# A change to a kernel

A Trainium2 kernel in raw Bass. Each change is traced through the code before it is run; then its result is given, and at the end why.

## The inputs

From the reference program:

~~~python
D_MODEL = 1024
BATCH = 1
SEQ = 128
DEPTH = 2
DEC_BATCH = 1
DEC_SEQ = 512
PAST_LEN = 128
GRID_W = 64
CHUNK = 128
N_MIXERS = 2
N_A = (DEPTH + 1) // 2
N_B = DEPTH // 2
A_HEADS = 4
A_DV = D_MODEL // A_HEADS
A_DK = A_DV // 2
A_IN = 2 * A_HEADS * A_DK + 2 * A_HEADS * A_DV + 4 * A_HEADS
A_FBIAS_LO = 3.0
A_FBIAS_HI = 6.0
B_HEADS = 8
B_DK = D_MODEL // B_HEADS
B_DV = 2 * D_MODEL // B_HEADS
B_IN = 2 * B_HEADS * B_DK + 2 * B_HEADS * B_DV
B_DECAY_BASE = 5.0
ROPE_BASE = 10000.0
D_FF = ((8 * D_MODEL // 3 + 127) // 128) * 128
CONV_W = 3
EPS = 1e-6
kernel_name = 'hybrid_mlstm_retention_diffusion_step'
F32 = jnp.float32
_drawn_inputs = setup_inputs
def setup_inputs(seed: int = 0) -> dict:
    key = jax.random.key(seed)
    ks = jax.random.split(key, 32)
    nrm = lambda k, shape, s: jax.random.normal(k, shape, F32) * s
    f_bias = jnp.linspace(A_FBIAS_LO, A_FBIAS_HI, A_HEADS, dtype=F32)
    b_gate = nrm(ks[10], (N_A, 4, A_HEADS), 0.1)
    b_gate = b_gate.at[:, 1].add(f_bias).at[:, 3].add(f_bias)
    decay = B_DECAY_BASE + jnp.arange(B_HEADS, dtype=F32) + nrm(ks[14], (N_B, 2, B_HEADS), 0.1)
    return {
        'x_prompt': nrm(ks[0], (BATCH, SEQ, D_MODEL), 1.0),
        'x_sample': nrm(ks[1], (DEC_BATCH, DEC_SEQ, D_MODEL), 1.0),
        'state_mlstm_C': nrm(ks[2], (DEC_BATCH, N_A, 2, A_HEADS, A_DK, A_DV), 0.5),
        'state_mlstm_n': nrm(ks[3], (DEC_BATCH, N_A, 2, A_HEADS, A_DK), 0.5),
        'state_mlstm_m': nrm(ks[4], (DEC_BATCH, N_A, 2, A_HEADS), 1.0),
        'state_ret_S': nrm(ks[5], (DEC_BATCH, N_B, 2, B_HEADS, B_DK, B_DV), 1.0),
        'c': nrm(ks[6], (DEC_BATCH, D_MODEL), 1.0),
        'c_ctx': nrm(ks[7], (D_MODEL,), 1.0),
        'norm_gain': 1.0 + nrm(ks[8], (DEPTH, 4, D_MODEL), 0.02),
        'ada_w': nrm(ks[9], (DEPTH, D_MODEL, 6 * D_MODEL), 0.5 * D_MODEL ** -0.5),
        'ada_b': nrm(ks[11], (DEPTH, 6 * D_MODEL), 0.1),
        'ml_w_in': nrm(ks[12], (N_A, D_MODEL, A_IN), D_MODEL ** -0.5),
        'ml_b_gate': b_gate,
        'ml_norm': 1.0 + nrm(ks[13], (N_A, A_HEADS, A_DV), 0.02),
        'ml_w_out': nrm(ks[15], (N_A, A_HEADS * A_DV, D_MODEL), (A_HEADS * A_DV) ** -0.5),
        'ret_w_in': nrm(ks[16], (N_B, D_MODEL, B_IN), D_MODEL ** -0.5),
        'ret_decay': decay,
        'ret_norm': 1.0 + nrm(ks[17], (N_B, B_HEADS, B_DV), 0.02),
        'ret_w_out': nrm(ks[18], (N_B, B_HEADS * B_DV, D_MODEL), (B_HEADS * B_DV) ** -0.5),
        'ffn_w_up': nrm(ks[19], (DEPTH, D_MODEL, 2 * D_FF), D_MODEL ** -0.5),
        'ffn_conv': nrm(ks[20], (DEPTH, CONV_W, 2 * D_FF), 0.5),
        'ffn_conv_b': nrm(ks[21], (DEPTH, 2 * D_FF), 0.02),
        'ffn_w_down': nrm(ks[22], (DEPTH, D_FF, D_MODEL), D_FF ** -0.5),
    }
def setup_inputs(seed=0):
    import zlib
    import numpy as np
    out = dict(_drawn_inputs(seed))
    spreads = {}
    factors = {'ml_norm': 7.803, 'ret_norm': 8.0, 'ffn_conv_b': 4.188}
    for name, (base, spread) in spreads.items():
        noise = np.random.default_rng([zlib.crc32(name.encode()), seed]).standard_normal(out[name].shape)
        drawn = base * np.exp(spread * noise) if base else spread * noise
        out[name] = __import__('jax').numpy.asarray(drawn.astype(out[name].dtype))
    for name, factor in factors.items():
        out[name] = (out[name] * factor).astype(out[name].dtype)
    return out
~~~

## The kernel

This version passes the check below. Parts that the changes do not touch are left out, as marked.

~~~python
from contextlib import ExitStack, contextmanager
import math
import numpy as np
import concourse.bass as bass
from concourse import mybir
F32 = mybir.dt.float32
F32R = mybir.dt.float32r
ACT = mybir.ActivationFunctionType
ALU = mybir.AluOpType
ds = bass.ds
P = 128
D_MODEL = 1024
# ... lines 13 to 15 left out
TOK = PROMPT + SAMPLE
HALF = TOK // 2
CH = TOK // P
# ... lines 19 to 60 left out
def hybrid_step(nc, x_prompt, x_sample, st_C, st_n, st_m, st_S, c_lat, c_ctx, norm_gain, ada_w, ada_b,
# ... lines 62 to 64 left out
    with ExitStack() as ctx:
# ... lines 66 to 202 left out
        AT = ctx.enter_context(nc.psum_tensor("AT", [P, 4, 512], F32))
# ... lines 204 to 225 left out
        early_full, early_made = [sem("early_full0"), sem("early_full1")], [sem("early_made0"), sem("early_made1")]
# ... lines 227 to 244 left out
        hn_ready, ht_full, h_ready = sem("hn_ready"), sem("ht_full"), sem("h_ready")
# ... lines 246 to 259 left out
        GROUPS = [A_HEADS // 2, B_HEADS // 2]
# ... lines 261 to 654 left out
        def _(a):
# ... lines 656 to 801 left out
            for layer in range(DEPTH):
# ... lines 803 to 910 left out
                else:
                    scn_h, stg = Tally(), Tally()
                    scn_h.n, stg.n = A_HEADS, A_HEADS
                    def ret_group(g, last, after=None, led=False):
                        evac_qkv(after=after, led=led)
                        for hh in range(2):
# ... lines 917 to 928 left out
                            elif not last:
# ... lines 930 to 938 left out
                            if last and hh == 1:
# ... lines 940 to 944 left out
                            if not last:
# ... lines 946 to 1086 left out
        def _(v):
# ... lines 1088 to 1218 left out
            for layer in range(DEPTH):
# ... lines 1220 to 1302 left out
                def head_tail(tile, hh, col, gates, from_psum, split_next, turning=(), apart=1024):
# ... lines 1304 to 1320 left out
                    for vh in range(2):
                        ins = v.scalar_tensor_tensor(
                            hT[:, tile + vh, :] if isinstance(tile, int) else
                            hT[:, ds(tile + vh, 1), :].rearrange("p a t -> p (a t)"),
                            ATf[:, vh * apart:vh * apart + TOK],
# ... lines 1326 to 1384 left out
                                                            ALU.mult, ALU.add))
                                if n < 3:
                                    link(ins)
                            ins.then_inc(st_ready, 1)
                        if hh == 0:
                            low_unit(1)
                        elif h == A_HEADS - 1:
                            low_unit(3)
                        for c in range(CH):
                            b = 2 * (c % 2)
                            v.wait_ge(o_full, CH * h + c + 1)
                            den = AT[:, b:b + 2, DV]
                            link(v.scalar_tensor_tensor(dn[:, :], den, -1.0, eqcol[:, c, h:h + 33:32], ALU.mult, ALU.max))
                            link(v.tensor_tensor(dn[:, :], den, dn[:, :], ALU.max))
                            link(v.reciprocal(dn[:, :], dn[:, :]))
                            link(v.tensor_scalar(hn[:, c, :], AT[:, b, 0:DV], dn[:, 0:1], None, ALU.mult))
                            v.scalar_tensor_tensor(hn[:, c, :], AT[:, b + 1, 0:DV], dn[:, 1:2], hn[:, c, :],
                                                   ALU.mult, ALU.add).then_inc(o_free, 1)
                            v.wait_ge(o_free, CH * h + c + 1)
                            ins = v.bn_stats(stats[:, c, :], hn[:, c, :])
                        link(ins)
                        head_tail(2 * h, hh, norm_col + 2 * h, EVACS_BEFORE_ML + 7 * (h // 2) + 6 + hh, False,
                                  hh if h < A_HEADS - 2 else None, OUT0_ORDER[0:2] if h == A_HEADS - 1 else (),
                                  TOK if h == A_HEADS - 1 else 1024)
                else:
                    scnt, dcnt, ocnt, gcount, swn = (Tally() for _ in range(5))
                    scnt.n = A_HEADS
                    dcnt.n = 2 * A_HEADS
                    ocnt.n = CH * A_HEADS
                    gcount.n = EVACS_BEFORE_RET
                    sin_n, sout_n = Tally(), Tally()
                    sout_n.n = 64 * A_HEADS
                    def ret_group(g, last, first=False):
                        for s in (2, 3):
                            low_unit(s)
                        if first:
                            ret_tables()
                        v.wait_ge(swap_in, swn.add(64))
                        cos = rope[:, 0:SAMPLE].unsqueeze(1).to_broadcast([P, 4, SAMPLE])
                        sin = rope[:, SAMPLE:].unsqueeze(1).to_broadcast([P, 4, SAMPLE])
                        v.tensor_tensor(swapped[:, :, :], swapped[:, :, :], sin, ALU.mult)
                        link(v.tensor_tensor(qk[:, :, PROMPT:TOK], qk[:, :, PROMPT:TOK], cos, ALU.mult))
                        v.tensor_tensor(qk[:, :, PROMPT:TOK], qk[:, :, PROMPT:TOK], swapped[:, :, :],
                                        ALU.add).then_inc(rope_ready, 1)
                        low_unit(0)
                        for hh in range(2):
                            head = g * 2 + hh
                            hd.add()
                            if first and hh == 0:
                                ret_diagonal()
                            v.wait_ge(score_full, scnt.add())
                            v.tensor_tensor(Pm[:, :, :], chunks(0), Dm[:, ds(head, 1), :].to_broadcast([P, CH, P]),
                                            ALU.mult).then_inc(p_ready, 1)
                            v.wait_ge(ds_full, dcnt.add())
                            v.wait_ge(ret_state_in, sin_n.add(32))
                            v.wait_ge(state_out, sout_n.now())
                            sout_n.add(32)
                            for d in range(2):
                                ins = v.tensor_copy(Sout[:, d, :], ATf[:, d * 1024:d * 1024 + DV])
                            ins.then_inc(out_staged, 1)
                            for n in range(1, 4):
                                for d in range(2):
                                    at = d * 1024 + n * DV
                                    ins = v.scalar_tensor_tensor(Sst[:, d, n, :], Sst[:, d, n - 1, :],
                                                                 cdcol[:, d, ds(head, 1)],
                                                                 ATf[:, at:at + DV], ALU.mult, ALU.add)
                                if n < 3:
                                    link(ins)
                            ins.then_inc(st_ready, 1)
                            if hh == 0:
                                low_unit(1)
                            elif last:
                                for k in range(4):
                                    low_h(k)
                                low_unit(3)
                                for k in range(4, 8):
                                    low_h(k)
                            v.wait_ge(o_full, ocnt.add())
                            for c in range(CH):
                                ins = v.bn_stats(stats[:, c, :], ATf[:, c * DV:(c + 1) * DV])
# ... lines 1465 to 1471 stand in the diff
                              h1=(highs[1], 3)) as g:
                        ret_group(g + 1, False)
                    ret_group(GROUPS[1] - 1, True)
                    pjn.add(14 * GROUPS[1] - 2)
                    for s in range(SLOTS):
                        outs[s].add(GROUPS[1] * (4, 4, CH, 1)[s])
                if layer == 0:
                    for k in OUT0_ORDER[2:]:
                        low_h(k)
                    for u in range(2):
                        v.wait_ge(h_split[u], highs[u].add())
                        v.tensor_tensor(turn_low[u][:, :], turn[u][:, :], OUT0_HIGH[u].bitcast(F32), ALU.subtract
                                        ).then_inc(l_split[u], 1)
                    v.wait_ge(row_in, ROWS_IN[0])
                    for c in range(CH):
                        v.wait_ge(run_done, CH + c + 1)
                        post_of_bank(0, 0, c, FIRST_BANKS[0][c])
                    for s in range(2):
                        low_lead(s, w_high[s], w_low[s])
                    v.wait_ge(x_back, 16 * CH)
                    for kind, c in END_STEPS:
                        end_step(0, kind, c, FIRST_BANKS[1])
                        if (kind, c) == ("u", 2):
                            modulate(P_OUT)
                            pre_factor(1, 0)
                            v.tensor_copy(wait_here[:, :], eps[:, :]).then_inc(factor_ready, 1)
                else:
                    for k in range(10, 2 * B_HEADS):
                        low_h(k)
                    for u in range(OUT1_UNITS - 2):
                        if u == 3:
                            modulate(P_TURN)
                            v.wait_ge(row_out, 160)
                            pre_factor(1, 1)
                            post_factor(1, 1)
                            v.tensor_copy(wait_here[:, :], eps[:, :]).then_inc(factor_ready, 2)
                            v.wait_ge(row_in, ROWS_IN[1] + 64)
                            for c in range(CH):
                                v.wait_ge(run_done, RUNS_AT[2] + CH * u + c + 1)
                                post_of_bank(2, 0, c, OUT_BANKS[0][c])
                        low_out1(u + 2)
                        if u >= 4:
                            low_lead(u - 4, lead_high_ret[u - 4], w_low[u - 4])
                    v.wait_ge(x_back, 16 * (CH + 1))
                    v.wait_ge(row_in, ROWS_IN[2])
                    for kind, c in END_STEPS:
                        end_step(2, kind, c, OUT_BANKS[1])
                def taps(t, b, led=False, early=False):
                    if led:
                        src, done = AT[:, 2 * b:2 * b + 2, :], lead_taps
                    else:
                        s = pjn.n % 2
                        pjn.add()
                        src, done = PJ[:, s, :, :], pj_free[s]
                    cut = LEAD if led or early else HALF
                    v.wait_ge(conv_begun, cvn.add())
                    pieces = ((0, 0, 1, PROMPT), (0, PROMPT, (cut - PROMPT) // GRID_W, GRID_W),
                              (1, 0, (TOK - cut) // GRID_W, GRID_W))
                    for tap in (0, 2):
                        scalar = cols[:, ds(t + (COL_CONV + (layer * 3 + tap) * 2 * FT + b * FT), 1)]
                        for bank, lo, n, w in pieces:
                            z = src[:, bank, lo:lo + n * w].rearrange("p (r w) -> p r w", w=w)
                            o = conv[:, b, bank * cut + lo:bank * cut + lo + n * w].rearrange("p (r w) -> p r w", w=w)
                            o, z = (o[:, :, 1:w], z[:, :, 0:w - 1]) if tap == 0 else (o[:, :, 0:w - 1], z[:, :, 1:w])
                            ins = v.scalar_tensor_tensor(o, z, scalar, o, ALU.mult, ALU.add)
                        if tap == 0:
                            link(ins)
                    ins.then_inc(done, 1)
                    return (done, 2 * layer + b + 1) if led else (done, free[s].add())
                def up_pair(t, tile, slot, led=False, early=False, wide=UNIT):
                    taps(t, 0, led, early)
                    if early:
                        low_weights(slot)
                    v.wait_ge(*taps(t, 1, led, early))
                    v.wait_ge(gelu_ready, gen.add())
                    v.tensor_tensor(conv[:, 1, :], conv[:, 0, :], conv[:, 1, :], ALU.mult).then_inc(prod_ready, 1)
                    if not early:
                        low_weights(slot, wide)
                    v.wait_ge(acth_ready, gen.now())
                    at = ds(tile, 1)
# ... lines 1552 to 1606 left out
        def _(pe):
# ... lines 1608 to 1694 left out
            def chunk_run(high, low, of_high, of_low, k0, nk, c, bank, first, last):
                for k in range(nk):
                    at = slice(k * WIDE, (k + 1) * WIDE)
                    for n, (x, w) in enumerate(((of_high, high), (of_high, low), (of_low, high))):
                        ins = pe.matmul(bank, x[:, k0 + k, c * P:(c + 1) * P], w[:, at],
                                        start=(first and k == 0 and n == 0), stop=(last and k == nk - 1 and n == 2))
# ... lines 1701 to 1788 left out
            for layer in range(DEPTH):
# ... lines 1790 to 1819 left out
                def turn_in_gate():
# ... lines 1821 to 1823 left out
                    turn_back()
# ... lines 1825 to 1875 left out
                def turn_back(apart=1024):
                    pe.wait_ge(hn_ready, hnn.add())
                    for vh in range(2):
                        for c in range(CH):
                            at = vh * apart + c * P
                            ins = pe.transpose(ATf[:, at:at + P], hn[:, c, vh * P:(vh + 1) * P], ident)
                    ins.then_inc(ht_full, 1)
# ... lines 1883 to 1895 left out
                def out_unit(u, chunks_of, steps=()):
                    if 0 in chunks_of:
                        pe.wait_ge(l_split[u % 2], splits[u % 2].add())
                        pe.wait_ge(htl_ready, KT + u % 4 * 4 + 4)
                    for c in chunks_of:
                        if u == 4:
                            if c == 0:
                                pe.wait_ge(mod_ready, P_TURN + 1)
                            elif c >= 2:
                                pe.wait_ge(bank_read, READ_AT[2] + (3, 2, 4)[c - 2])
                                pe.wait_ge(y_squared, 20 + (3, 2, 4)[c - 2])
                        if u == 0 and c == 3:
                            pe.wait_ge(h_ready, A_HEADS + B_HEADS)
                        out_run(u, c).then_inc(run_done, 1)
                        for k in steps.get(c, ()) if steps else ():
                            early_step(TURN_N + k, P_TURN, k)
                        if u == 3 and c == 0:
                            ada_turn(P_TURN)
# ... lines 1914 to 1917 left out
                if layer == 0:
# ... lines 1919 to 1921 left out
                    for g in range(GROUPS[0]):
                        last = g == GROUPS[0] - 1
# ... lines 1924 to 1928 left out
                        for hh in range(2):
# ... lines 1930 to 1942 left out
                            in_pieces = not (hh == 1 and last)
# ... lines 1944 to 1959 left out
                                for n in range(4):
                                    c = n if d == 0 or n == 0 else CH - n
                                    ins = pe.matmul(AT[:, n, 0:DV + 1], kz[d][:, c, :], vt[:, c, hh, :], start=True, stop=True)
                                ins.then_inc(ds_full, 1)
                            if in_pieces:
                                project_piece(piece_slot, 1 - hh, range(6, KT))
                            else:
                                out_raw(2)
                            pe.wait_ge(st_ready, 2 * h + 2)
                            pe.wait_ge(qz_ready, 2 * h + 2)
                            for c in range(CH):
                                if c >= 2:
                                    pe.wait_ge(o_free, CH * h + c - 1)
                                for d in range(2):
                                    o = AT[:, 2 * (c % 2) + d, 0:DV + 1]
                                    ins = pe.matmul(o, W[:, d, c, :], vt[:, c, hh, :], start=True, stop=(c == 0))
                                    if c:
                                        ins = pe.matmul(o, qz[d][:, c - 1, :], Cst[:, d, c - 1 if d == 0 else CH - 1 - c, :],
                                                        start=False, stop=True)
                                ins.then_inc(o_full, 1)
                            if hh == 0:
                                turn_in_gate()
                            elif not last:
                                q_tile(1)
                            else:
                                out_raw(3)
                                pe.wait_ge(o_free, CH * A_HEADS - 1)
                                out_raw(4)
                            if hh == 1:
                                turn_back(TOK if last else 1024)
                else:
                    full[0].add()
                    full[1].add()
                    lead_tokens(1, lead_high_ml, ring_low, (0, P), 256)
                    hrn.n = scn.n = A_HEADS
                    stc.n, qzn.n = 2 * A_HEADS, 2 * A_HEADS
                    pe.wait_ge(ml_zero, 6)
                    def ret_group(last, led=False):
                        kv(None, led)
                        pe.wait_ge(rope_ready, ron.add())
                        for hh in range(2):
                            pe.wait_ge(h_ready, hrn.now())
                            hrn.add()
                            scores(hh)
                            gate_slot = None
                            if hh == 0:
                                gate(0)
                            elif not last:
                                gate(3)
                            else:
                                gate_slot = pj_slot()
                                project_piece(gate_slot, 1, range(0, 4), 1)
                            pe.wait_ge(p_ready, scn.add())
                            pe.wait_ge(kz_ready, scn.now())
                            for d in range(2):
                                for n in range(4):
                                    c = n if d == 0 or n == 0 else CH - n
                                    at = d * 1024 + n * DV
                                    ins = pe.matmul(ATf[:, at:at + DV], kz[d][:, c, :], vt[:, c, hh, 0:DV],
                                                    start=True, stop=True)
                            ins.then_inc(ds_full, 1)
                            if hh == 0:
                                gate(1)
                            elif not last:
                                q_tile(0)
                            else:
                                project_piece(gate_slot, 1, range(4, KT), 1)
                            pe.wait_ge(st_ready, stc.add())
                            pe.wait_ge(qz_ready, qzn.add(2))
                            for c in range(CH):
                                o = ATf[:, c * DV:(c + 1) * DV]
                                ins = pe.matmul(o, Pm[:, c, :], vt[:, c, hh, 0:DV], start=True, stop=(c == 0))
                                if c:
                                    for d in range(2):
                                        ins = pe.matmul(o, qz[d][:, c - 1, :], Sst[:, d, c - 1 if d == 0 else CH - 1 - c, :],
                                                        start=False, stop=(d == 1))
                            ins.then_inc(o_full, 1)
                            if hh == 0:
                                turn_in_gate()
                            elif not last:
# ... lines 2040 to 2048 stand in the diff
                              **per(2, 2, 1, 1)):
                        ret_group(False)
                    ret_group(True)
                if layer == 0:
                    pe.wait_ge(l_split[1], splits[1].add())
                    for half in range(2):
                        pe.wait_ge(htl_ready, 2 * half + 2)
                        for c in range(CH):
                            ins = chunk_run(w_high[1][:, half * 2 * WIDE:], ring_low[3][:, half * 2 * WIDE:], h_both[:, 0:KT, :],
                                            h_both[:, KT:, :], 4 + 2 * half, 2, c, FIRST_BANKS[0][c], False, half == 1)
                            if half == 1:
                                ins.then_inc(run_done, 1)
                    early_step(2 * KT, P_OUT, 0)
                    def run(i, c):
                        if c == 0:
                            pe.wait_ge(l_split[i], splits[i].add())
                            pe.wait_ge(htl_ready, KT)
                        if i == 0 and c != 1:
                            pe.wait_ge(bank_read, (1, 0, 3, 2, 4)[c])
                            pe.wait_ge(y_squared, (1, 0, 3, 2, 4)[c])
                        return chunk_run(OUT0_HIGH[i], turn_low[i], h_both[:, 0:KT, :], h_both[:, KT:, :], 4 * i, 4, c,
                                         FIRST_BANKS[1][c], i == 0, i == 1)
                    last_runs(0, run)
# ... lines 2072 to 2078 stand in the diff
                        out_unit(u, range(CH))
                    def run(i, c):
                        if c == 0:
                            pe.wait_ge(l_split[i], splits[i].add())
                        return out_run(6 + i, c)
                    last_runs(2, run)
                    lead_tokens(2, lead_high_ret, w_low, (0, KT * P), P)
                def down_run(part, n, c):
                    nh, k0, nk = LAST_UNITS[part][n]
                    return chunk_run(w_high[n % 2], w_low[n % 2], act_high, act_low, k0, nk, c, PART_BANKS[part][nh][c],
                                     n % 3 == 0, n % 3 == 2)
                def bank_free(part, nh, c):
                    read = READ_AT[2 * layer + 1]
                    if part == 0 and nh == 1:
                        if c == 0:
                            pe.wait_ge(pj_free[1], free[1].now())
                        elif c >= 2:
                            pe.wait_ge(bank_read, read + c - 1)
                    elif nh == 0:
                        if c == 0 and read + 10 * part > 0:
                            pe.wait_ge(bank_read, read + 10 * part)
                        elif c == CH - 1:
                            pe.wait_ge(pj_free[0], free[0].now())
                    elif c < 2:
                        pe.wait_ge(bank_read, read + 10 + 2 * c + 1)
                    elif c == 2:
                        pe.wait_ge(pj_free[1], free[1].now())
                def last_down(part):
                    assert pjn.n % 2 == 0
                    units = LAST_UNITS[part]
                    for n, (nh, k0, nk) in enumerate(units):
                        if part == 1 and n == 4:
                            break
                        pe.wait_ge(l_split[n % 2], splits[n % 2].add())
                        for c in range(CH):
                            if n % 3 == 0:
                                bank_free(part, nh, c)
                            if n < 3 and c == 0:
                                pe.wait_ge(act_ready, FT * layer + HALVES[0] * part + k0 + nk)
                            down_run(part, n, c).then_inc(run_done, 1)
                            if part == 0 and layer == 0:
                                for k in GAP_AT.get(CH * n + c, ()):
                                    if k == 0:
                                        pe.wait_ge(pj_free[0], free[0].now())
                                    early_step(GAP_N + k, P_GAP, k)
                                if n == 3 and c == 0:
                                    ada_turn(P_GAP)
                    if part == 0:
                        pe.wait_ge(bank_read, READ_AT[2 * layer + 1] + 7)
                        if layer == 0:
                            pe.wait_ge(mod_ready, P_GAP + 1)
                        return
                    def run(i, c):
                        if c == 0:
                            pe.wait_ge(l_split[i], splits[i].add())
                        return down_run(1, 4 + i, c)
                    last_runs(2 * layer + 1, run)
                for kind, turns, first in FFN:
                    out_per = 2 if kind == "up" else 1
                    def ffn_unit(j):
                        pe.wait_ge(l_split[j], splits[j].add())
                        for b in range(2):
                            s = pj_slot()
                            project_split(w_high[j], w_low[j], KT, b * KT * P, P, u_high, u_low, s).then_inc(made[j], 1)
                    if kind == "down":
                        last_down(int(first > 0))
                        continue
                    begun = int(first == 0)
                    with loop(pe, turns - begun, pjn=(pjn, 2 * out_per), f0=(free[0], out_per), f1=(free[1], out_per),
                              sp0=(splits[0], 1), sp1=(splits[1], 1)):
                        for j in range(2):
                            ffn_unit(j)
                for s in range(2):
                    full[s].add(FT + 2 * len(LAST_UNITS[0]))
_INS = ['x_prompt', 'x_sample', 'state_mlstm_C', 'state_mlstm_n', 'state_mlstm_m', 'state_ret_S', 'c', 'c_ctx',
        'norm_gain', 'ada_w', 'ada_b', 'ml_w_in', 'ml_b_gate', 'ml_norm', 'ml_w_out', 'ret_w_in', 'ret_decay',
        'ret_norm', 'ret_w_out', 'ffn_w_up', 'ffn_conv', 'ffn_conv_b', 'ffn_w_down']
_OUTS = [(1, PROMPT, D_MODEL), (1, SAMPLE, D_MODEL), (1, 1, 2, A_HEADS, DK, DV), (1, 1, 2, A_HEADS, DK),
         (1, 1, 2, A_HEADS), (1, 1, 2, B_HEADS, DK, DV)]
def shape_constants():
# ... lines 2159 to 2202 left out
~~~

## The check

Each version is built for the chip and then run in the instruction-level simulator with its race detector on. The run must end, and the outputs must be finite and agree with the reference within bounds. A version can fail by a data race, a semaphore race, a deadlock, NaN or inf, wrong values, a read of memory that it has not written, or a refusal by the build. The simulator fills memory that was never written with NaN and refuses most reads of bytes that still belong to an earlier tile.

## Change 1, to the kernel above

~~~diff
--- before.py
+++ after.py
@@ -1465,7 +1465,8 @@
                             link(ins)
                             gcount.add(6 if hh == 0 else 1)
                             head_tail(g * 4 + 2 * hh, hh, g * 4 + (norm_col + 2 * hh), gcount.now(), True,
-                                      (2 if hh == 0 else None) if last else hh, range(8, 10) if last and hh == 1 else ())
+                                      (2 if hh == 0 else None) if last else hh, range(8, 10) if last and hh == 1 else (),
+                                      TOK if last and hh == 1 else 1024)
                     ret_group(0, False, True)
                     with loop(v, GROUPS[1] - 2, own=(own, 9), hd=(hd, 2), sc=(scnt, 2), dc=(dcnt, 2), oc=(ocnt, 2),
                               gc=(gcount, 7), sw=(swn, 64), si=(sin_n, 64), so=(sout_n, 64), h0=(highs[0], 3),
@@ -2040,9 +2041,9 @@
                                 q_tile(1)
                             else:
                                 pe.wait_ge(pj_free[0], free[0].now())
-                                out_unit(0, range(2))
+                                out_unit(0, (0, 1, 4))
                             if hh == 1:
-                                turn_back()
+                                turn_back(TOK if last else 1024)
                     ret_group(False, True)
                     with loop(pe, GROUPS[1] - 2, pjn=(pjn, 14), f0=(free[0], 7), f1=(free[1], 7), h=(hrn, 2), sc=(scn, 2),
                               st=(stc, 2), qz=(qzn, 4), hn=(hnn, 2), ro=(ron, 1), sp0=(splits[0], 3), sp1=(splits[1], 3),
@@ -2072,7 +2073,7 @@
                     lead_tokens(0, w_high, w_low, (0, KT * P), P)
                 else:
                     pe.wait_ge(pj_free[1], free[1].now())
-                    out_unit(0, range(2, CH), {3: (0,), 4: (1,)})
+                    out_unit(0, (2, 3), {3: (0, 1)})
                     out_unit(1, range(CH), {0: (2,), 2: (3,), 4: (4,)})
                     out_unit(2, range(CH), {0: (5,), 2: (6,), 4: (7,)})
                     for u in range(3, OUT1_UNITS - 2):
~~~

### Trace

1. The hunks in order.
- Vector `head_tail` call in layer 1: an eighth argument, `TOK if last and hh == 1 else 1024`. It alters which columns of `ATf` are read.
- Tensor `ret_group` tail: `out_unit(0, range(2))` becomes `out_unit(0, (0, 1, 4))`, and `turn_back()` becomes `turn_back(TOK if last else 1024)`. They touch the bank `OUT_BANKS[0][4]`, `run_done` and the `ATf` columns written.
- Tensor code after the groups: `range(2, CH), {3: (0,), 4: (1,)}` becomes `(2, 3), {3: (0, 1)}`. It touches `run_done` and the early steps.

2. Do the new arguments bind as intended? The signature is `head_tail(tile, hh, col, gates, from_psum, split_next, turning=(), apart=1024)`. The call passes tile, hh, col, `gcount.now()`, True, the split, the range or `()`, then the spacing. The eighth lands on `apart`, so binding closes.

3. Do writer and reader agree on columns? TOK = 128 + 512 = 640 and CH = 5. The writer uses `at = vh * apart + c * P`: vh 0 gives 0, 128, ..., 512, and vh 1 gives 640, 768, 896, 1024, 1152. The reader takes `ATf[:, vh * apart:vh * apart + TOK]`: 0..639 and 640..1279. These match. No 128-column piece crosses a multiple of 512, so each transpose stays in one bank. `hh == 0` goes through `turn_in_gate`, whose `turn_back()` keeps 1024, as the vector side does. A middle group has `last` false and keeps 1024 on both sides. Layout closes. The last turn now fills banks 0, 1 and half of 2, leaving `AT` bank 3 alone.

4. Is `AT` bank 3 free when chunk 4 is issued, if chunk 4 lives there? In the last head the state matmuls write `d * 1024 + n * DV`; d = 1, n = 2, 3 fill 1536..2047, which is bank 3. The vector engine reads them in the n = 2 and n = 3 updates; the n = 2 pair is followed by `link(ins)`, and the n = 3, d = 1 instruction carries `then_inc(st_ready, 1)`. The tensor engine passes `pe.wait_ge(st_ready, stc.add())` before the output matmuls. Those use `ATf[:, c * DV:(c + 1) * DV]`, columns 0..1279, so bank 3 is idle from there on.

5. Could chunk 4 in bank 3 collide with vector reads? The Trainium skill says PSUM conflicts are judged by bank and quadrant. Concurrent `bn_stats` reads 0..1279, banks 0 to 2, and the later gated read with `apart` = 640 also stops at 1279. With the old 1024 the second half would have reached 1663, in bank 3; the first hunk removes that. No collision there.

6. Is `OUT_BANKS[0][4]` bank 3? Its definition is left out. The old order ran chunk 4 after `pe.wait_ge(h_ready, A_HEADS + B_HEADS)` at c == 3, which suits an `AT` bank, while chunks 0 to 2 needed only the `pj_free` waits. Layer 0 does the parallel thing: `out_raw(4)` after `o_free` reaches CH * A_HEADS - 1 = 19, when chunk 3's banks 2 and 3 have been read, and then `turn_back(TOK ...)`. That suits bank 3 for layer 0's chunk 4. For layer 1 the bank remains unprinted; no printed line contradicts it.

7. Are chunk 4's operands ready? `0 in chunks_of` holds for `(0, 1, 4)`, so `l_split[0]` and `htl_ready` at KT + 4 are waited. Those are the same low tiles and unit that chunks 0 and 1 use, whole over TOK. The second call lacks 0 and does not count the split twice.

8. Do counts hold? Unit 0 gives three `run_done` increments, then two: still five. The visible vector wait is `RUNS_AT[2] + CH * u + c + 1` with u == 3, after unit 0 as a whole. Waits inside `low_out1` are left out; a wait on whole units is unaffected.

9. Do the early steps move before their bank is free? Order was c2, c3, step 0, c4, step 1; it is now c2, c3, step 0, step 1. Both still follow the `h_ready` wait at c == 3. Their order among themselves, with unit 1 starting at step 2, is kept. As c4 formerly ran between steps 0 and 1 of one accumulation, it presumably has another bank than theirs.

10. Can anything deadlock? Chunk 4 adds no wait before `hn_ready`; `h_ready` is still waited only after `turn_back` signals `ht_full`. No cycle arises.

11. No fault is established. The riskiest access is chunk 4's write before the last turn; `pe.wait_ge(st_ready, stc.add())` and the 640 spacing close it for bank 3, the unseen bank table being the residue. A pass is forecast.

Verdict before the run: it passes the check (chance of passing: 80 in 100).

### Result

The version passed the check. It also gave the right result on a Trainium2 chip.

## Why change 1 passed

A near version failed with a data race:

~~~text
PsumBankConflict: PSUM bank conflict (core 0): DVE READ(AT) and the earlier PE WRITE(AT) both use PSUM bank 5, partitions 0-31, and nothing orders them: the earlier instruction is PE instruction #7238 and engine DVE is only synchronized with PE instructions through #7225.
Prior Instruction I-10729 :  PE Matmult wait:S[early_full0]>=192 out=[dt.float32@AT_set+512:[[2048, 32], [1, 512]]] in=[dt.float32@turn0_set:[[2048, 128], [1, 512]], dt.float32@silu_c_set:[[46, 128], [1, 32]]] start_tensor_calc=True stop_tensor_calc=False tile_size=(128, 32) tile_position=(0, 0) 
[cut]
~~~

From that version to this one:

~~~diff
--- before.py
+++ after.py
@@ -1466,5 +1466,6 @@
                             gcount.add(6 if hh == 0 else 1)
                             head_tail(g * 4 + 2 * hh, hh, g * 4 + (norm_col + 2 * hh), gcount.now(), True,
-                                      (2 if hh == 0 else None) if last else hh, range(8, 10) if last and hh == 1 else (), apart=TOK if last and hh == 1 else 1024)
+                                      (2 if hh == 0 else None) if last else hh, range(8, 10) if last and hh == 1 else (),
+                                      TOK if last and hh == 1 else 1024)
                     ret_group(0, False, True)
                     with loop(v, GROUPS[1] - 2, own=(own, 9), hd=(hd, 2), sc=(scnt, 2), dc=(dcnt, 2), oc=(ocnt, 2),
@@ -2073,5 +2074,5 @@
                 else:
                     pe.wait_ge(pj_free[1], free[1].now())
-                    out_unit(0, (2, 3), {2: (0,), 3: (1,)})
+                    out_unit(0, (2, 3), {3: (0, 1)})
                     out_unit(1, range(CH), {0: (2,), 2: (3,), 4: (4,)})
                     out_unit(2, range(CH), {0: (5,), 2: (6,), 4: (7,)})
~~~

The tightest place is early step 0, which follows chunk 3 of `out_unit(0, (2, 3), {3: (0, 1)})`. In the near version `{2: (0,), 3: (1,)}` issued it after chunk 2. Inside `out_unit` the line `if u == 0 and c == 3:` with `pe.wait_ge(h_ready, A_HEADS + B_HEADS)` (12) comes before chunk 3 only, so step 0 ran ahead of it.

The message shows the result: a PE matmul waiting on `early_full0` writes `AT_set+512`, 512 columns, partitions 0-31. That is `AT` bank 1, named PSUM bank 5. DVE reads that bank, ordered with PE only through #7225, while the write is #7238. The DVE line is cut; likely it is the last `head_tail` reading `ATf[:, vh * apart:vh * apart + TOK]`. At 640 spacing the halves are 0..639 and 640..1279, and both touch bank 1.

With key 3 both early steps follow the wait. The passing kernel's `{3: (0,), 4: (1,)}` had the same protection. The first hunk only turns a keyword into a position, with the same value. The rule comes from the message, and the Trainium skill's PSUM page agrees: accesses by two engines to one bank and quadrant must be ordered. The line that raises `h_ready` and the body of `early_step` are left out.

The trace in hindsight. Step 9 decided it: "Both still follow the h_ready wait at c == 3." It did not see that step 0 writes `AT` bank 1, which the message shows, and step 11 ranked chunk 4's write as the riskiest instead. Step 6 rested on the left-out `OUT_BANKS`, step 8 partly on the left-out `low_out1`, step 9's "presumably has another bank" on a guess, and step 10 on unseen signals. The pass, on the simulator and on a chip, settles that the moved chunk 4 and the new order of `run_done` do no harm; it does not print chunk 4's bank.

To carry over. When work attached to a loop trip is moved between trips, check whether it still comes after a wait that sits inside one particular trip, and which PSUM bank that work writes while another engine reads.
